# A change to a kernel

A Trainium2 kernel in Tile. Each change is traced through the code before it is run; then its result is given, and at the end why.

## The inputs

From the reference program:

~~~python
D_MODEL = 1024
BATCH = 1
SEQ = 256
DEPTH = 1
PLE_DIM = 256
HEAD_DIM = 64
D_MIX = D_MODEL
SB_HEADS = D_MIX // 2 // HEAD_DIM
RET_HEADS = D_MIX // 2 // HEAD_DIM
SB_WIDTH = SB_HEADS * HEAD_DIM
RET_WIDTH = RET_HEADS * HEAD_DIM
D_IN = 3 * SB_WIDTH + 4 * RET_WIDTH
Q_BLOCK = 128
RET_CHUNK = 128
ROPE_BASE = 10000.0
N_EXPERTS = 32
TOP_K = 4
D_EXPERT = D_MODEL
SWIGLU_LIMIT = 7.0
SWIGLU_ALPHA = 1.702
MOE_BLOCK = 128
EPS = 1e-6
DEPTH_2 = 2
CHUNK = 64
N_MIXERS = 2
N_LAYERS_A = (DEPTH_2 + 1) // 2
N_LAYERS_B = DEPTH_2 // 2
SGU_BLOCK = 128
SGU_WIDTH = 2 * D_MODEL
SGU_GROUPS = 16
SGU_GROUP_DIM = SGU_WIDTH // SGU_GROUPS
RWKV_HEAD_DIM = 64
RWKV_HEADS = D_MODEL // RWKV_HEAD_DIM
DECAY_LORA = 64
AAA_LORA = 64
MV_LORA = 32
GATE_LORA = 128
FFN_HIDDEN = 4 * D_MODEL
RMS_EPS = 1e-6
LN_EPS = 1e-5
GN_EPS = 64e-5
_drawn_inputs = setup_inputs
def setup_inputs(seed=0):
    out = dict(first_inputs(seed))
    for name, value in second_inputs(seed + 1).items():
        if name != "x":
            out[name + "_2"] = value
    return out
def setup_inputs(seed=0):
    import zlib
    import numpy as np
    out = dict(_drawn_inputs(seed))
    spreads = {}
    factors = {'sb_q_gain': 3.634,
     'sb_k_gain': 2.885,
     'b_up_gate': 5.627,
     'b_down': 6.476,
     'g_ple_norm': 8.0,
     'sgu_b_in_2': 6.988,
     'sgu_ln_g_2': 5.258,
     'sgu_ln_b_2': 8.0,
     'rwkv_w_lora_a_2': 8.0,
     'rwkv_w_lora_b_2': 8.0,
     'rwkv_a0_2': 7.311,
     'rwkv_k_k_2': 29.043,
     'rwkv_k_a_2': 5.419,
     'rwkv_ln_g_2': 6.317,
     'rwkv_ln_b_2': 28.106}
    for name, (base, spread) in spreads.items():
        noise = np.random.default_rng([zlib.crc32(name.encode()), seed]).standard_normal(out[name].shape)
        drawn = base * np.exp(spread * noise) if base else spread * noise
        out[name] = __import__('jax').numpy.asarray(drawn.astype(out[name].dtype))
    for name, factor in factors.items():
        out[name] = (out[name] * factor).astype(out[name].dtype)
    return out
~~~

## The kernel

This version passes the check below. Parts that the changes do not touch are left out, as marked.

~~~python
from contextlib import ExitStack
from itertools import chain
import numpy as np
import concourse.bass as bass
import concourse.tile as tile
from concourse import mybir
F32 = mybir.dt.float32
F32R = mybir.dt.float32r
BF16 = mybir.dt.bfloat16
I32 = mybir.dt.int32
U32 = mybir.dt.uint32
AF = mybir.ActivationFunctionType
ALU = mybir.AluOpType
AX = mybir.AxisListType
S = 256
D = 1024
KD = D // 128
NT = S // 128
EXP = 32
# ... lines 20 to 93 left out
    out, at = {}, 0
# ... lines 95 to 98 left out
def small_arrays(i):
    cols = np.concatenate([np.asarray(f(i)).reshape(n, 128) for _, n, f in col_layout()]).T
    rows = np.concatenate([np.asarray(f(i)).reshape(1, n) for _, n, f in row_layout()], axis=1)
    out = {"cols": cols, "rows": rows}
    for n, tables in enumerate(const_tables()):
        out[f"consts{n}"] = np.concatenate(list(tables.values()), axis=1)
    return {k: np.ascontiguousarray(v) for k, v in out.items()}
class Net:
    def __init__(self, tc, ctx, a):
        self.tc, self.nc, self.ctx, self.a = tc, tc.nc, ctx, a
        self.const = ctx.enter_context(tc.tile_pool(name="const", bufs=1))
        self.wp = ctx.enter_context(tc.tile_pool(name="wp", bufs=RING))
        self.res = ctx.enter_context(tc.tile_pool(name="res", bufs=1))
# ... lines 112 to 118 stand in the diff
    def pump(self):
        while self.queue:
            if self.queue[0][0] == "end":
                self.live.append((*self.queue.pop(0), None))
                continue
            room = next((r for r in self.rooms if r[1]), None)
# ... lines 125 to 128 left out
            if kind == "slot":
                self.slots.append(t)
# ... lines 131 to 133 left out
            self.live.append((kind, v, room))
# ... lines 135 to 137 left out
    def extend(self, pool, n):
        self.rooms.append([pool, n, n])
# ... lines 140 to 142 left out
    def get(self):
        _, v, room = self.live.pop(0)
        self.got.append(room)
        return v
# ... lines 147 to 157 left out
    def split(self, src, pool, tag, bufs, engine=None):
        shape = [128] + list(src.shape[1:])
        hi = pool.tile(shape, F32R, tag=tag + "h", name=tag + "h", bufs=bufs)
        lo = pool.tile(shape, F32R, tag=tag + "l", name=tag + "l", bufs=bufs)
        return self.split_to(src, hi, lo, engine)
    def split_to(self, src, hi, lo, engine=None):
        nc = self.nc
        nc.scalar.activation(out=hi, in_=src, func=AF.Copy)
        (engine or nc.vector).tensor_tensor(lo, src, hi.bitcast(F32), op=ALU.subtract)
# ... lines 167 to 170 left out
    def fill_one(self, engine=None):
        kind, w, _ = self.live[0]
# ... lines 173 to 178 left out
        self.half = 1 - self.half
# ... lines 180 to 182 left out
    def gran(self, ahead=True):
# ... lines 184 to 188 left out
    def granules(self, ctx, side="right"):
        if self.gp:
            return
        self.gp = ctx.enter_context(self.tc.tile_pool(name="gran", bufs=1, side=side))
# ... lines 193 to 202 left out
    def bank(self, tag, bufs, shape=(128, 512)):
# ... lines 204 to 206 left out
    def tp(self):
        return self.bank("tp", 2)
    def ms(self):
        return self.bank("ms", 2)
# ... lines 211 to 220 left out
    def col(self, name):
        o, n = self.coff[name]
        return self.ct[:, o : o + n]
# ... lines 224 to 227 left out
        at, width = offsets([(name, v.shape[1]) for name, v in const_tables()[n].items()])
# ... lines 229 to 234 left out
    def rstd(self, out, ssq, n, eps):
        nc = self.nc
        nc.vector.tensor_scalar(out, ssq, 1.0 / n, eps, op0=ALU.mult, op1=ALU.add)
        nc.scalar.activation(out=out, in_=out, func=AF.Sqrt)
        nc.vector.reciprocal(out=out, in_=out)
    def square(self, x, t, c):
        junk = self.small.tile([128, 512], BF16, tag="junk", name="junk", bufs=1)
        self.nc.scalar.activation(
            out=junk, in_=x[:, t, c * 512 : (c + 1) * 512], func=AF.Square, accum_out=self.ssq[:, t, c : c + 1]
        )
    def squares(self, x):
        self.ssq = self.small.tile([128, NT, 2], F32, tag="ssq", name="ssq")
        for t in range(NT):
            for c in range(2):
                self.square(x, t, c)
    def factors(self):
        ss = self.small.tile([128, NT], F32, tag="ss", name="ss")
        rs = self.small.tile([128, NT], F32, tag="rs", name="rs")
        self.nc.vector.tensor_tensor(ss, self.ssq[:, :, 0], self.ssq[:, :, 1], op=ALU.add)
        self.rstd(rs, ss, D, 1e-6)
        return rs
    def load_sqrt(self):
        d = self.small.tile([128, 1], F32, tag="sqrt", name="sqrt")
        self.nc.scalar.activation(out=d, in_=self.tab("ones")[:, 0:1], func=AF.Sqrt)
    def spread(self, rs, pool):
        nc = self.nc
        p = self.ms()
        for t in range(NT):
            d = self.small.tile([128, 128], F32, tag="diag", name="diag")
            nc.vector.tensor_scalar(d, self.tab("ident"), rs[:, t : t + 1], None, op0=ALU.mult)
            nc.tensor.matmul(p[:, t * 128 : (t + 1) * 128], self.tab("ones"), d, start=True, stop=True)
# ... lines 266 to 284 stand in the diff
        lo = pool.tile([128, KD, S], F32R, tag="xTl", name="xTl")
# ... lines 286 to 294 stand in the diff
                pp[t, c], [v[:, t * 128 : (t + 1) * 128] for v in xk], [v[:, 0, c * 512 : (c + 1) * 512] for v in w], k == 0, k == nk - 1
            )
        k0 = 0
        if begun:
            k0 = begun[0]
            begun[1](product)
        nxt = get(k0)
        for k in range(k0, nk - 2):
            w, xk, nxt = self.gran(), nxt, get(k + 1)
            for c in range(2):
                for t in range(NT):
# ... lines 306 to 315 stand in the diff
            for kk in range(2):
# ... lines 317 to 322 stand in the diff
        for k0 in range(0, KD, 4):
            for m0 in range(0, 4, 2):
                w = self.gran()
                order = [(m, kk) for m in range(2) for kk in range(4)] if k0 else [(m, kk) for kk in range(4) for m in range(2)]
                for m, kk in order:
                    k = k0 + kk
                    self.mm3(pp[m0 + m][:, :S], [v[:, kk, m * 128 : (m + 1) * 128] for v in w], [v[:, k] for v in x], k == 0, k == KD - 1)
                if k0:
                    for m in range(2):
                        finish(m0 + m, pp[m0 + m][:, :S])
                n = k0 // 2 + m0 // 2
                if n in after:
                    after[n]()
    def splitter(self, src, pool, bufs=3):
        return lambda k: self.split(src[:, k], pool, "xs", bufs)
    def add_to(self, x, scale=None):
        self.ssq = self.small.tile([128, NT, 2], F32, tag="ssq", name="ssq")
        self.load_sqrt()
        def finish(t, c, p):
            o = x[:, t, c * 512 : (c + 1) * 512]
            if scale is None:
                self.nc.vector.tensor_tensor(o, o, p, op=ALU.add)
            else:
                self.nc.vector.scalar_tensor_tensor(o, p, scale[:, t : t + 1], o, op0=ALU.mult, op1=ALU.add)
            self.square(x, t, c)
        return finish
    def mixers(self, x, xs, room):
        with ExitStack() as ctx, ExitStack() as early:
            self.granules(ctx, "left")
            mr = ctx.enter_context(self.tc.tile_pool(name="mxr", bufs=1))
            mp = early.enter_context(self.tc.tile_pool(name="mx", bufs=1, side="right"))
            def done():
                early.close()
                self.extend(room.enter_context(self.tc.tile_pool(name="more", bufs=1, side="right")), MORE)
            self._mixers(x, xs, mp, mr, done)
    def rope_tables(self, mp):
# ... lines 359 to 386 left out
        for nm, gname in (("rq", "rq_gain"), ("rk", "rk_gain")):
            tab = mp.tile([128, 2, NT, 64], F32, name="rope" + nm)
            for half in range(2):
                for i in range(2):
                    src = half if i == 0 else 1 - half
                    g = self.row(gname)[:, src * 32 : src * 32 + 32].unsqueeze(1).to_broadcast([128, NT, 32])
                    nc.vector.scalar_tensor_tensor(
                        tab[:, i, :, half * 32 : half * 32 + 32], sc[:, 1 - i], -1.0 if i and not half else 1.0, g, op0=ALU.mult, op1=ALU.mult
# ... lines 395 to 397 left out
    def _mixers(self, x, xs, mp, mr, done):
        nc = self.nc
        H, HD = 8, 64
        ident = self.tab("ident")
        flat = lambda v: v.rearrange("p h d -> p (h d)")
        z = mp.tile([128, H, 384], F32, name="z", tag="z")
        sp = mp.tile([128, H, 384], F32, name="sp", tag="sp")
        self.load_tables(1, mp)
        qT = xs.rearrange("p t (a s) -> p (t a) s", s=S).rearrange("p (m h) s -> p m h s", h=2)
# ... lines 407 to 413 stand in the diff
        rs_x = self.factors()
        rgT = mr.tile([128, 4, S], F32, name="rgT")
        raws, psum, T, V, rope = {}, {}, {}, {}, {}
        def chunk(nm):
            pp = psum[nm] = [self.acc() for t in range(NT)]
            for k0 in range(0, KD, 2):
                w = self.gran()
                for kk in range(2):
                    k = k0 + kk
                    for t in range(NT):
                        self.mm3(pp[t], [v[:, k, t * 128 : (t + 1) * 128] for v in xT], [v[:, kk] for v in w], k == 0, k == KD - 1)
                yield
        def heads(nm):
            pp = psum[nm]
            raw = mp.tile([128, NT, H, HD], F32, name="raw", tag="raw", bufs=3)
            ss = self.small.tile([128, NT * H], F32, tag="ssh", name="ssh")
            for t in range(NT):
                sq = mp.tile([128, H, HD], F32, name="sq", tag="sq", bufs=3)
                nc.scalar.activation(out=flat(sq), in_=pp[t], func=AF.Square, scale=rs_x[:, t : t + 1])
                nc.vector.tensor_reduce(out=ss[:, t * H : (t + 1) * H], in_=sq, axis=AX.X, op=ALU.add)
                nc.scalar.activation(out=flat(raw[:, t]), in_=pp[t], func=AF.Copy, scale=rs_x[:, t : t + 1])
                yield
            rs = self.small.tile([128, NT * H], F32, tag="rsh", name="rsh")
            self.rstd(rs, ss, HD, 1e-6)
            if nm[0] == "r":
                nc.vector.tensor_tensor(rs, rs, self.tab(nm + "_dec"), op=ALU.mult)
            r = raw.rearrange("p t h d -> p (t h) d")
            nc.gpsimd.tensor_tensor(r, r, rs.unsqueeze(2).to_broadcast([128, NT * H, HD]), op=ALU.mult)
# ... lines 442 to 457 left out
        def heads_T(nm):
            raw = raws[nm]
            out = T[nm] = qT if nm[1] == "q" else mp.tile([128, 4, S], F32, name="kT", tag="kT")
            for pr in range(0, 4, 2):
                pt = self.tp()
# ... lines 463 to 540 left out
        def gate(rsb):
            pp = [self.acc() for m in range(4)]
# ... lines 543 to 555 left out
        def normed(t):
# ... lines 557 to 559 left out
            rs = self.small.tile([128, H], F32, tag="grs", name="grs")
# ... lines 561 to 570 left out
        def yb_T():
            for pr in range(0, 4, 2):
                pt = self.tp()
# ... lines 574 to 586 left out
        self.together((4, chunk("rq")), (6, chain(heads_T("aq"), heads("ak"))))
        self.together((4, chunk("rk")), (12, chain(heads_T("ak"), sb_scores())), (5, heads("rq")))
# ... lines 589 to 593 left out
        self.together((4, gate(rsb)), (8, chain(sb_weights(0), sb_weights(4))))
        nc.scalar.activation(out=rgT, in_=rgT, func=AF.Silu)
        yb = mr.tile([128, NT, H, HD], F32, name="yb")
        scs = mp.tile([128, H, 384], F32, name="scs", tag="sp")
        catT = mr.tile([128, KD, S], F32, name="catT", tag="xTh")
        self.together((8, ret_scores()))
        self.load_sqrt()
        self.together((4, chain(ret_values(0), ret_values(1))))
        self.together((4, chain(sb_values(0), sb_values(2))), (6, chain(normed(0), normed(1))))
        done()
        halves = mr.tile([128, 4, 2, S], F32R, name="halves", tag="xTl")
        def get(k):
            if k == 4:
                yb_T()
            return self.split_to(catT[:, k], halves[:, k % 4, 0], halves[:, k % 4, 1])
        self.ssq = self.small.tile([128, NT, 2], F32, tag="ssq", name="ssq")
        def finish(t, c, p):
            o = x[:, t, c * 512 : (c + 1) * 512]
# ... lines 612 to 618 stand in the diff
        hT = tp_.tile([128, KD, S], F32, name="mhT")
        def evac(k, p):
            g = self.col("g_ffn")[:, k : k + 1]
            if k % 2:
# ... lines 623 to 629 stand in the diff
        gates = mp.tile([128, NT, EXP], F32, name="gates")
        mask = tp_.tile([128, NT, EXP], F32, name="mask")
        mask16 = tp_.tile([128, NT, EXP], BF16, name="mask16")
        rank = mp.tile([128, NT, EXP], F32, name="rank")
# ... lines 634 to 637 left out
        hot = tp_.tile([128, NT, 4, EXP], F32, name="hot")
        wr = self.wr.rearrange("p k e -> p (k e)")
        for t in range(NT):
            p = self.ms()
            for k in range(KD):
                nc.tensor.matmul(
                    p[:, :128], hT[:, k, t * 128 : (t + 1) * 128], wr[:, k * EXP : k * EXP + 128], start=k == 0, stop=k == KD - 1
                )
            nc.vector.scalar_tensor_tensor(lg[:, t], p[:, :EXP], rs[:, t : t + 1], self.row("b_router"), op0=ALU.mult, op1=ALU.add)
# ... lines 647 to 649 left out
        iota = self.tab("iota")[:, :EXP].unsqueeze(1).to_broadcast([128, 4, EXP])
        for t in range(NT):
            nc.vector.tensor_tensor(hot[:, t], iota, idf[:, t, 0:4].unsqueeze(2).to_broadcast([128, 4, EXP]), op=ALU.is_equal)
# ... lines 653 to 655 left out
        p = self.ms()
# ... lines 657 to 724 left out
    def onehot(self, slots, rs, engine=None):
        o = self.ma.tile([128, NT, 2, CAP], F32, name="oh", tag="oh")
        for i, (rank, e) in enumerate(slots):
            for t in range(NT):
                (engine or self.nc.gpsimd).tensor_scalar(
                    o[:, t, i], self.tab("iota"), rank[:, t, e : e + 1], rs[:, t : t + 1], op0=ALU.is_equal, op1=ALU.mult
                )
        return o.rearrange("p t i s -> p t (i s)")
    def gated_onehot(self, slots, gates, engine=None):
        g = self.ma.tile([128, NT, 2, CAP], F32, name="go", tag="go")
        for i, (rank, e) in enumerate(slots):
            for t in range(NT):
                (engine or self.nc.gpsimd).tensor_scalar(
                    g[:, t, i], self.tab("iota"), rank[:, t, e : e + 1], gates[:, t, e : e + 1], op0=ALU.is_equal, op1=ALU.mult
                )
        return g.rearrange("p t i s -> p t (i s)")
    def gather(self, o, xs, xeT):
        nc = self.nc
        for c in range(2):
            p = self.tp()
            for j in range(4):
                f0 = (4 * c + j) * 128
                for t in range(NT):
                    nc.tensor.matmul(p[:, j * 128 : (j + 1) * 128], xs[:, t, f0 : f0 + 128], o[:, t], start=t == 0, stop=t == NT - 1)
            g = self.col("g_ffn")[:, 4 * c : 4 * c + 4].unsqueeze(2).to_broadcast([128, 4, 128])
            nc.vector.tensor_tensor(xeT[:, 4 * c : 4 * c + 4], p.rearrange("p (j s) -> p j s", j=4), g, op=ALU.mult)
            yield
    def gate_T(self, go, goT):
        nc = self.nc
        p = self.tp()
        for t in range(NT):
            nc.tensor.transpose(p[:, t * 128 : (t + 1) * 128], go[:, t], self.tab("ident"))
        nc.scalar.activation(out=goT, in_=p[:, :S], func=AF.Copy)
        yield
    def slot_tiles(self):
        return self.ma.tile([128, KD, 128], F32, name="xeT", tag="xeT", bufs=2), self.ma.tile([128, S], F32, name="goT", tag="goT", bufs=2)
    def up(self, sel, xeT, pieces, between=()):
        nc = self.nc
        between = iter(between)
        banks = [self.acc() for _ in range(4)]
# ... lines 765 to 774 left out
        for _ in between:
# ... lines 776 to 783 left out
        for c in range(2):
# ... lines 785 to 787 left out
            nc.vector.tensor_scalar(g, banks[c], 7.0, None, op0=ALU.min)
            nc.scalar.activation(out=o, in_=g, func=AF.Sigmoid, scale=1.702)
            nc.vector.tensor_scalar(l, banks[2 + c], 7.0, -7.0, op0=ALU.min, op1=ALU.max)
# ... lines 791 to 793 left out
    def down(self, h, pieces):
        nc = self.nc
        hT = self.mp.tile([128, KD, 128], F32, name="hT", tag="hT")
        for c in range(2):
            p = self.tp()
            for j in range(4):
                nc.tensor.transpose(p[:, j * 128 : (j + 1) * 128], h[:, c * 512 + j * 128 :][:, :128], self.tab("ident"))
            nc.vector.tensor_copy(hT[:, 4 * c : 4 * c + 4].rearrange("p j s -> p (j s)"), p)
        banks = [self.acc() for _ in range(2)]
        for k in range(0, KD, 2):
            w = next(pieces)
            for kk in range(2):
                for c, p in enumerate(banks):
                    for i in range(2):
                        nc.tensor.matmul(
                            p[i * 64 : i * 64 + 64], hT[:, k + kk, i * CAP : (i + 1) * CAP], w[i][:, kk, c * 512 : (c + 1) * 512],
                            start=k + kk == 0, stop=k + kk == KD - 1,
                        )
        next(pieces)
        y = self.mp.tile([128, D], F32, name="y", tag="y")
        for c, p in enumerate(banks):
            nc.scalar.activation(out=y[:, c * 512 : (c + 1) * 512], in_=p, func=AF.Copy)
# ... lines 816 to 828 stand in the diff
            self.extend(room.enter_context(tc.tile_pool(name="rest", bufs=1, side="right")), REST)
            m1 = ctx.enter_context(tc.tile_pool(name="moe1", bufs=1))
            self.ma = ctx.enter_context(tc.tile_pool(name="moea", bufs=1))
            pair = lambda e: [(rank, e), (rank, e + 1)]
            with tc.tile_pool(name="moe0", bufs=1) as m0:
                steps = self.route(x, m1, m0)
                rank, gates, rs = next(steps)
                xeT, goT = self.slot_tiles()
                for _ in self.gather(self.onehot(pair(0), rs, nc.vector), xs, xeT):
                    pass
                next(steps)
            with tc.tile_pool(name="moeb", bufs=1) as mb:
                self.expert_biases(mb)
                go = self.gated_onehot(pair(0), gates)
                self.up_biases(m1, mb)
# ... lines 844 to 867 stand in the diff
                    room.close()
# ... lines 869 to 878 stand in the diff
            self.free()
            self.free()
            if n in (7, 11):
                yield None
    def overflow(self, x, xs, rank, gates, rs):
        nc, tc, a = self.nc, self.tc, self.a
        most = nc.values_load(self.most, min_val=0, max_val=S)
        with tc.If(most > CAP):
            with tc.tile_pool(name="ovf", bufs=1) as op, tc.For_i(0, EXP, 1) as e:
                re = op.tile([128, NT, 1], F32, name="re")
                ge = op.tile([128, NT, 1], F32, name="ge")
                se = op.tile([96, 1], BF16, name="se")
                nc.gpsimd.dma_start(out=re, in_=rank[:, :, bass.ds(e, 1)], allow_slow_non_contiguous=True)
                nc.gpsimd.dma_start(out=ge, in_=gates[:, :, bass.ds(e, 1)], allow_slow_non_contiguous=True)
                nc.gpsimd.dma_start(out=se, in_=self.sel16[:, bass.ds(e, 1)], allow_slow_non_contiguous=True)
                def pieces():
                    for n in range(12):
                        w = op.tile([128, PIECE], F32, tag="ow", name="ow")
                        src, nk = (a["w_up_gate"], 1) if n < 8 else (a["w_down"], 2)
                        r0 = n % 8 * nk * 128
                        w = w.rearrange("p (k n) -> p k n", k=nk)
                        nc.gpsimd.dma_start(
                            out=w, in_=src[0][bass.ds(e, 1), r0 : r0 + nk * 128].rearrange("a (k p) n -> p (a k) n", p=128)
                        )
                        yield w, w
                        if n in (7, 11):
                            yield None
                for base in range(CAP, S, 2 * CAP):
                    ps = pieces()
                    slots = []
                    for b in (base, base + CAP):
                        r = op.tile([128, NT, 1], F32, name="rb", tag="rb", bufs=2)
                        nc.gpsimd.tensor_scalar(r, re, -float(b), None, op0=ALU.add)
                        slots.append((r, 0))
                    xeT, goT = self.slot_tiles()
                    for _ in chain(self.gather(self.onehot(slots, rs), xs, xeT), self.gate_T(self.gated_onehot(slots, ge), goT)):
                        pass
                    for _ in self.combine(x, self.down(self.up([se, se], xeT, ps), ps), goT):
                        pass
    def ple_ahead(self, pool):
        nc, tc, a = self.nc, self.tc, self.a
        self.pe = pool.tile([128, NT, D], F32, name="pe")
        with tc.tile_pool(name="plea", bufs=1) as pp:
            p = pp.tile([128, NT, 256], F32, name="p")
            nc.gpsimd.dma_start(out=p, in_=a["p"][0, 0].rearrange("(t p) d -> p t d", p=128))
            pt = self.tp()
            for k in range(2):
                for t in range(NT):
                    nc.tensor.transpose(pt[:, (k * NT + t) * 128 :][:, :128], p[:, t, k * 128 : (k + 1) * 128], self.tab("ident"))
            pT = pp.tile([128, 2, S], F32, name="pT")
            nc.vector.tensor_copy(pT.rearrange("p k s -> p (k s)"), pt)
            w = self.get()
            for t in range(NT):
                for c in range(2):
                    b = self.ms()
# ... lines 934 to 937 left out
                    nc.vector.tensor_copy(self.pe[:, t, c * 512 : (c + 1) * 512], b)
            self.free()
    def ple(self, x):
        nc, tc, a = self.nc, self.tc, self.a
# ... lines 942 to 954 stand in the diff
                nc.scalar.activation(out=o, in_=b, func=AF.Sigmoid, scale=rs[:, t : t + 1])
                e = nc.gpsimd if t else nc.vector
# ... lines 957 to 969 stand in the diff
            nc.vector.tensor_tensor(rs2, rs, rs, op=ALU.mult)
            h = fp.tile([128, 32, S], F32, name="h1")
            for n in range(8):
                def finish(m, p):
# ... lines 974 to 981 stand in the diff
        self.se = res.tile([128, 16, 128], F32, name="sgu_e")
        with tc.tile_pool(name="sguw", bufs=1) as sp:
            ws = sp.tile([128, 16, 128], F32, name="ws")
            nc.gpsimd.dma_start(out=ws, in_=a["sgu_w_s_2"][0].rearrange("g i j -> i g j"))
            nc.vector.memset(ws[0:64, :, 64:128], 0.0)
            nc.gpsimd.dma_start(out=self.se, in_=a["sgu_b_s_2"][0:1].partition_broadcast(128).rearrange("p a g i -> p (a g) i"))
            for g in range(0, 16, 4):
                p = self.tp()
# ... lines 990 to 992 left out
            for g in range(0, 16, 4):
                p = self.ms()
                nc.tensor.matmul(p, self.tab("ones"), self.wsT[:, g : g + 4].rearrange("p g i -> p (g i)"), start=True, stop=True)
                for j in range(4):
                    nc.vector.scalar_tensor_tensor(
                        self.se[:, g + j], p[:, j * 128 : (j + 1) * 128], self.col("sgu_b")[:, g + j : g + j + 1], self.se[:, g + j],
# ... lines 999 to 1004 left out
            in_=self.a["sgu_b_in_2"][:, 2048:].partition_broadcast(128).rearrange("p a n -> p (a n)"),
        )
    def sgu(self, x):
        nc, tc, a = self.nc, self.tc, self.a
# ... lines 1009 to 1022 stand in the diff
                    nc.vector.bn_stats(out=st[:, t, c], in_=o)
            mv = sp.tile([128, NT, 2], F32, name="mv")
            rv = sp.tile([128, NT], F32, name="rv")
            for t in range(NT):
# ... lines 1027 to 1032 left out
            rsb = self.spread(rs, sp)
            for n in range(4):
                def finish(m, p):
                    m += 4 * n
                    z = sp.tile([128, S], F32, tag="gate", name="gate", bufs=3)
                    nc.vector.tensor_tensor(z, p, rsb, op=ALU.mult)
                    nc.scalar.activation(out=u[:, m], in_=z, func=AF.Gelu, bias=self.col("sgu_bu")[:, m : m + 1])
                self.chunk_W(xT, finish)
            def gated(g):
                p = self.ms() if g % 2 else self.tp()
                for t in range(NT):
                    nc.tensor.matmul(p[:, t * 128 : (t + 1) * 128], v[:, t, g * 128 : (g + 1) * 128], self.wsT[:, g], start=True, stop=True)
                s = sp.tile([128, NT, 128], F32, tag="gate", name="gate", bufs=3)
                nc.vector.scalar_tensor_tensor(
                    s, p[:, :S].rearrange("p (t i) -> p t i", t=NT), self.col("sgu_g")[:, g : g + 1],
                    self.se[:, g].unsqueeze(1).to_broadcast([128, NT, 128]), op0=ALU.mult, op1=ALU.add,
                )
                nc.vector.tensor_tensor(u[:, g], u[:, g], s.rearrange("p t i -> p (t i)"), op=ALU.mult)
                return self.split(u[:, g], sp, "xs", 3)
            ahead = [gated(0), gated(1)]
            def get(k):
# ... lines 1054 to 1060 stand in the diff
            self._rwkv(x, rp, gc, ctx)
        self.give(7)
    def _rwkv(self, x, rp, gc, ctx):
        nc, tc, a = self.nc, self.tc, self.a
        NCH, C, HP = 4, 64, 8
        ident = self.tab("ident")
        small, col = self.small, self.col
        mm = nc.tensor.matmul
        left, right, late = ExitStack(), ExitStack(), ExitStack()
# ... lines 1070 to 1081 left out
        tiles = [self.scratch() for _ in range(7)]
# ... lines 1083 to 1087 left out
        rm2 = right.enter_context(tc.tile_pool(name="rm2", bufs=1, side="right"))
        rm = left.enter_context(tc.tile_pool(name="rm", bufs=1))
# ... lines 1090 to 1094 left out
        lo = rm.tile([128, 2 * S], F32, name="lo")
# ... lines 1096 to 1104 left out
        mu = col("mu")
        rs = self.factors()
        diag = []
        for t in range(NT):
            diag.append(small.tile([128, 128], F32, tag="diag", name="diag"))
            nc.vector.tensor_scalar(diag[t], ident, rs[:, t : t + 1], None, op0=ALU.mult)
# ... lines 1111 to 1113 left out
        def halves(ks, to, engine):
            hi, rest = to[0][:, ks], to[1][:, ks]
            nc.scalar.activation(out=hi, in_=xm[:, ks], func=AF.Copy)
            engine.tensor_tensor(rest, xm[:, ks], hi.bitcast(F32), op=ALU.subtract)
        def ready(k):
            mixed(1, k)
            halves(slice(k, k + 1), xA, nc.vector)
        def evac(k, p):
            nc.scalar.activation(out=hT[:, k, 1:], in_=p, func=AF.Copy, scale=col("nmix")[:, 8 + k : 9 + k])
# ... lines 1123 to 1129 stand in the diff
        nc.vector.tensor_tensor(
            bonus, self.tab("bsel").unsqueeze(1).to_broadcast([128, HP, 2]), col("r_k").unsqueeze(2).to_broadcast([128, HP, 2]), op=ALU.mult
        )
        nc.gpsimd.memset(lo, 0.0)
# ... lines 1134 to 1138 left out
        def gate_mix(k):
            nc.scalar.activation(out=xg[:, k], in_=xx[:, k], func=AF.Copy, scale=mu[:, 40 + k : 41 + k])
            nc.gpsimd.tensor_tensor(xg[:, k], xg[:, k], hT[:, k, 1:], op=ALU.add)
        def lora_a():
            p = self.ms()
# ... lines 1144 to 1149 left out
            nc.scalar.activation(out=lo[64:128, S:], in_=p[64:128, :S], func=AF.Copy)
            nc.scalar.activation(out=lo[0:64, :S], in_=p[0:64, :S], func=AF.Tanh)
        def lora_b(m):
            p = self.acc()
            mm(p, lb[:, m * 128 : (m + 1) * 128], lo, start=True, stop=True)
            nc.scalar.activation(out=cum[:, m], in_=p[:, :S], func=AF.Sigmoid, bias=col("w0")[:, m : m + 1])
            nc.scalar.activation(out=kka[:, m], in_=p[:, S:], func=AF.Sigmoid, bias=col("a0")[:, m : m + 1])
# ... lines 1157 to 1169 left out
        squares = {}
        def key(m, p):
            if m % 2 == 0:
                squares[m] = rm2.tile([128, 2, S], F32, name="sqk", tag="sqk", bufs=4)
# ... lines 1174 to 1195 left out
        def half(n, f):
# ... lines 1197 to 1339 left out
        def factors(i):
            f = tiles[1][:, 1024 + i % 2 * 512 :][:, :512].rearrange("p (m s) -> p m s", m=2)
            nc.gpsimd.tensor_tensor(f, r[:, 2 * i : 2 * i + 2], k2[:, 2 * i : 2 * i + 2], op=ALU.mult)
            for j in range(2):
                g, m = (2 * i + j) // 4, (2 * i + j) % 4
                for c in range(NCH):
                    o = c * 8 + m * 2
                    mm(pb[g * 64 : g * 64 + 64, o : o + 2], f[:, j, c * C : (c + 1) * C], bonus[:, 2 * i + j], start=True, stop=True)
# ... lines 1348 to 1411 left out
        def maps(c):
            br, be = blk[c % 2], blk[2 + c % 2]
            last = c == NCH - 1
# ... lines 1415 to 1429 left out
            def total(g, j0):
# ... lines 1431 to 1433 left out
                for j in range(2):
                    m = 4 * g + j0 + j
                    kt = kz[:, 1 + m * NCH + c]
                    lo, hi = (kt, sel) if g == 0 else (sel, kt)
# ... lines 1438 to 1479 left out
        def normed(c, h0=0, n=8):
# ... lines 1481 to 1484 left out
            rs = small.tile([128, 8], F32, tag="grs", name="grs")
# ... lines 1486 to 1498 left out
        def turned(c):
            p = self.tp()
            for j in range(4):
                nc.tensor.transpose(p[:, j * 128 : (j + 1) * 128], Y[:, c, j * 128 : (j + 1) * 128], ident)
            p4 = p.rearrange("p (j g t) -> p g j t", j=4, g=2)
            for g in range(2):
                nc.scalar.activation(out=yT[:, 4 * g : 4 * g + 4, c * C : (c + 1) * C], in_=p4[:, g], func=AF.Copy)
            yield
        first, out = maps(0), values_out()
        for _ in range(2):
            next(first)
        for _ in range(4):
# ... lines 1511 to 1522 left out
        before = normed(c - 1)
# ... lines 1524 to 1526 left out
        xp = ctx.enter_context(tc.tile_pool(name="ro", bufs=1))
        xs = [[xp.tile([128, S], F32R, name=f"xs{k}{i}") for i in range(2)] for k in range(KD)]
        def operand(k, t, engine=None):
            ts = slice(t * 128, t * 128 + 128)
            return self.split_to(yT[:, k, ts], *[v[:, ts] for v in xs[k]], engine)
        ahead = 3
        for _ in range(2):
            self.fill_one(nc.gpsimd)
        self.together((2, before))
        for k in range(ahead):
            operand(k, 0, nc.gpsimd)
        w = [self.grans.pop(0) for _ in range(2)]
        last = [normed(c, h0, 4) for h0 in (0, 4)]
        self.together((4, last[0]))
        self.fill_one(nc.gpsimd)
        w.append(self.grans.pop(0))
        self.together((4, last[1]))
        def begun(product):
            for t in range(NT):
                if t:
                    self.together((1, turned(c - 1)), (1, turned(c)))
                    for k in range(ahead):
                        operand(k, t)
                for k in range(ahead):
                    for n in range(2):
                        product(t, n, k, w[k], xs[k])
        def get(k):
# ... lines 1554 to 1560 stand in the diff
            first = first[0] if first else 0
            steps += [(first + (1 - first) * i / n, j) for i in range(n)]
        for _, j in sorted(steps):
            next(streams[j][1])
# ... lines 1565 to 1567 left out
    def final(self, x, out):
        nc = self.nc
        rs = self.factors()
        for c in range(2):
            cs = slice(c * 512, (c + 1) * 512)
            nc.vector.scalar_tensor_tensor(x[:, 0, cs], x[:, 0, cs], rs[:, 0:1], self.fg[:, cs], op0=ALU.mult, op1=ALU.mult)
            nc.scalar.activation(out=x[:, 1, cs], in_=x[:, 1, cs], func=AF.Copy, scale=rs[:, 1:2])
# ... lines 1575 to 1577 left out
def pieces_T(w, nk=2):
    return [("T", w[r : r + nk * 128].rearrange("(k p) n -> p k n", p=128)) for r in range(0, w.shape[0], nk * 128)]
# ... lines 1580 to 1603 left out
def all_pieces(a):
# ... lines 1605 to 1609 left out
    ffn = [pieces_C(a["ffn_w1_2"][i], "W") + pieces_T(a["ffn_w2_2"][i]) for i in range(2)]
# ... lines 1611 to 1617 left out
def network(tc, a, out):
    with ExitStack() as ctx, tc.manual_schedule():
# ... lines 1620 to 1625 left out
        with ExitStack() as gc:
            with ExitStack() as c:
                mx = c.enter_context(tc.tile_pool(name="moex", bufs=1))
                xs = mx.tile([128, NT, D], F32, name="xs")
# ... lines 1630 to 1641 left out
            with tc.tile_pool(name="fin", bufs=1) as fp:
# ... lines 1643 to 1660 left out
~~~

## The check

Each version is built for the chip and then run in the instruction-level simulator with its race detector on. The run must end, and the outputs must be finite and agree with the reference within bounds. A version can fail by a data race, a semaphore race, a deadlock, NaN or inf, wrong values, a read of memory that it has not written, or a refusal by the build. The simulator fills memory that was never written with NaN and refuses most reads of bytes that still belong to an earlier tile. Tile gives a tile its slot at its first write; tiles of one tag take their slots in the order in which the code first writes them, while other ready work may be reordered; a deadlock over slots is found when the kernel is built. The race detector takes semaphore waits and drains, with what follows from them, as order. Queue order serves between TensorE's matmuls and transposes, except in the row-tile case below; on another engine it does not order a compute instruction's write after an earlier compute instruction's read, whatever the distance. It also counts as data races, when nothing orders them, two engines on one PSUM bank and 32-partition quadrant, reads included; two matmuls from different row tiles of one tiling mode into one bank and quadrant; and two Pool instructions in which different Q7 cores both read or both write the same 16 partitions, the cores being counted from each operand's start partition. A wait on an engine's compute instruction covers its earlier compute instructions. Most reads of SBUF or PSUM bytes last written under another tensor's name are refused, padding included.

## Change 1, to the kernel above

~~~diff
--- before.py
+++ after.py
@@ -112,7 +112,7 @@
         self.small = ctx.enter_context(tc.tile_pool(name="small", bufs=2))
         self.ps = ctx.enter_context(tc.tile_pool(name="ps", bufs=1, space=bass.MemoryType.PSUM))
         self.queue, self.live, self.slots, self.rooms = [], [], [], [[self.wp, RING, RING]]
-        self.gp, self.grans, self.half, self.got = None, [], 0, []
+        self.gp, self.grans, self.half, self.got, self.ahead = None, [], 0, [], None
     def stream(self, pieces):
         self.queue += pieces
         self.pump()
@@ -266,19 +266,27 @@
         out = pool.tile([128, S], F32, tag="rsb", name="rsb")
         nc.scalar.activation(out=out, in_=p[:, :S], func=AF.Copy)
         return out
-    def to_T(self, x, evac, scale=None):
-        banks = [self.tp(), self.tp(), self.ms(), self.ms()]
+    def turn(self, x, n, scale=None):
+        banks = [self.ms(), self.ms()] if n else [self.tp(), self.tp()]
         for i, pt in enumerate(banks):
-            for n in range(2):
+            for j in range(2):
                 for t in range(NT):
-                    o, v = pt[:, (n * NT + t) * 128 :][:, :128], x[:, t, (4 * n + i) * 128 :][:, :128]
+                    o, v = pt[:, (j * NT + t) * 128 :][:, :128], x[:, t, (4 * n + 2 * j + i) * 128 :][:, :128]
                     if scale:
                         self.nc.tensor.matmul(o, v, scale[t], start=True, stop=True)
                     else:
                         self.nc.tensor.transpose(o, v, self.tab("ident"))
-        for n in range(2):
+        return banks
+    def turned(self, banks, n, evac):
+        for j in range(2):
             for i, pt in enumerate(banks):
-                evac(4 * n + i, pt[:, n * S : (n + 1) * S])
+                evac(4 * n + 2 * j + i, pt[:, j * S : (j + 1) * S])
+    def turn_ahead(self, x):
+        self.ahead = self.turn(x, 0)
+    def halves_T(self, x, evac):
+        banks, self.ahead = self.ahead or self.turn(x, 0), None
+        self.turned(banks, 0, evac)
+        return lambda: self.turned(self.turn(x, 1), 1, evac)
     def to_T3(self, x, gain, pool):
         nc = self.nc
         hi = pool.tile([128, KD, S], F32R, tag="xTh", name="xTh")
@@ -286,9 +294,8 @@
         def evac(k, p):
             nc.scalar.activation(out=hi[:, k], in_=p, func=AF.Copy, scale=gain[:, k : k + 1])
             nc.vector.scalar_tensor_tensor(lo[:, k], p, gain[:, k : k + 1], hi[:, k].bitcast(F32), op0=ALU.mult, op1=ALU.subtract)
-        self.to_T(x, evac)
-        return hi, lo
-    def proj_T(self, get, nk, finish, begun=None):
+        return (hi, lo), self.halves_T(x, evac)
+    def proj_T(self, get, nk, finish, begun=None, then=None):
         pp = {(t, c): self.acc() for c in range(2) for t in range(NT)}
         def product(t, c, k, w, xk):
             self.mm3(
@@ -306,10 +313,12 @@
                     product(t, c, k, w, xk)
         last = [(nk - 2, self.gran(), nxt), (nk - 1, self.gran(False), get(nk - 1))]
         for t, c, n in ((0, 0, 0), (1, 0, 0), (0, 1, 0), (0, 0, 1), (1, 0, 1), (1, 1, 0), (0, 1, 1), (1, 1, 1)):
+            if then and n and t and c:
+                then()
             product(t, c, *last[n])
             if n:
                 finish(t, c, pp[t, c])
-    def chunk_T(self, x):
+    def chunk_T(self, x, after={}):
         pp = [self.acc() for t in range(NT)]
         for k0 in range(0, KD, 2):
             w = self.gran()
@@ -317,6 +326,8 @@
                 k = k0 + kk
                 for t in range(NT):
                     self.mm3(pp[t], [v[:, k, t * 128 : (t + 1) * 128] for v in x], [v[:, kk] for v in w], k == 0, k == KD - 1)
+                if k in after:
+                    after[k]()
         return pp
     def chunk_W(self, x, finish, after={}):
         pp = [self.acc() for m in range(4)]
@@ -407,7 +418,8 @@
         nc.gpsimd.memset(qT, 0.0)
         sbq = mp.tile([128, 1], F32, name="sbq")
         nc.vector.tensor_scalar(sbq, self.col("sbq"), 0.125, None, op0=ALU.mult)
-        xT = self.to_T3(x, self.col("g_mix"), mr)
+        xT, late = self.to_T3(x, self.col("g_mix"), mr)
+        late()
         self.fill()
         self.load_sqrt()
         self.squares(x)
@@ -612,7 +624,7 @@
             nc.vector.tensor_tensor(o, o, p, op=ALU.add)
             self.square(x, t, c)
             nc.gpsimd.tensor_copy(xs[:, t, c * 512 : (c + 1) * 512], o)
-        self.proj_T(get, KD, finish)
+        self.proj_T(get, KD, finish, then=lambda: self.turn_ahead(x))
     def route(self, x, mp, tp_):
         nc = self.nc
         ident = self.tab("ident")
@@ -623,7 +635,7 @@
                 nc.scalar.activation(out=hT[:, k], in_=p, func=AF.Copy, scale=g)
             else:
                 nc.vector.tensor_scalar(hT[:, k], p, g, None, op0=ALU.mult)
-        self.to_T(x, evac)
+        self.halves_T(x, evac)()
         rs = mp.tile([128, NT], F32, name="mrs")
         nc.vector.tensor_copy(rs, self.factors())
         lg = tp_.tile([128, NT, EXP], F32, name="lg")
@@ -816,13 +828,13 @@
         return y
     def combine(self, x, y, goT):
         nc = self.nc
-        for t in range(NT):
-            for c in range(2):
+        for c in range(2):
+            for t in range(NT):
                 p = self.ms()
                 nc.tensor.matmul(p, goT[:, t * 128 : (t + 1) * 128], y[:, c * 512 : (c + 1) * 512], start=True, stop=True)
                 o = x[:, t, c * 512 : (c + 1) * 512]
                 nc.vector.tensor_tensor(o, o, p, op=ALU.add)
-            yield
+                yield
     def moe(self, x, xs, room, opened, aside={}):
         nc, tc, a = self.nc, self.tc, self.a
         with ExitStack() as ctx:
@@ -844,24 +856,29 @@
                 first = self.down_biases(x, gates, mb)
                 next(first)
             self.mp = ctx.enter_context(tc.tile_pool(name="moe", bufs=1))
-            wait = None
+            more = ()
+            def prepared(e):
+                xeT, goT = self.slot_tiles()
+                oh, go = self.onehot(pair(e), rs), self.gated_onehot(pair(e), gates)
+                return (xeT, goT), chain(self.gather(oh, xs, xeT), self.gate_T(go, goT))
             for e in range(0, EXP, 2):
-                between = [] if e else [self.gate_T(go, goT)]
-                if wait:
-                    between.append(self.combine(x, *wait))
+                between = [more] if e else [self.gate_T(go, goT), first]
+                if e + 2 < EXP:
+                    if e + 4 < EXP:
+                        nxt, steps = prepared(e + 2)
+                        between.append(steps)
                 else:
-                    between.append(first)
-                nxt = None
-                if e + 2 < EXP:
-                    nxt = self.slot_tiles()
-                    oh, go = self.onehot(pair(e + 2), rs), self.gated_onehot(pair(e + 2), gates)
-                    between += [self.gather(oh, xs, nxt[0]), self.gate_T(go, nxt[1])]
+                    for _ in more:
+                        pass
+                    self.overflow(x, xs, rank, gates, rs)
+                    (xeT, goT), steps = prepared(e)
+                    for _ in steps:
+                        pass
                 pieces = self.pair_pieces()
                 sel = [self.sel16[:, e + i : e + i + 1] for i in range(2)]
                 h = self.up(sel, xeT, pieces, chain(*between))
-                wait = (self.down(h, pieces), goT)
-                if nxt:
-                    xeT, goT = nxt
+                more = self.combine(x, self.down(h, pieces), goT)
+                xeT, goT = nxt
                 if e == 8:
                     self.withdraw()
                 if e == 10:
@@ -869,10 +886,11 @@
                     opened()
                 if e in aside:
                     aside[e]()
-            for _ in self.combine(x, *wait):
-                pass
+            for _ in range(3):
+                next(more)
+            self.turn_ahead(x)
+            next(more)
             self.fill()
-            self.overflow(x, xs, rank, gates, rs)
     def pair_pieces(self):
         for n in range(12):
             yield self.get(), self.get()
@@ -942,13 +960,10 @@
         with ExitStack() as ctx:
             pp = ctx.enter_context(tc.tile_pool(name="ple", bufs=1))
             self.granules(ctx)
-            xT = self.to_T3(x, self.col("g_ple"), pp)
+            xT, late = self.to_T3(x, self.col("g_ple"), pp)
             self.fill()
-            self.load_sqrt()
-            self.squares(x)
-            rs = self.factors()
-            self.ssq = self.small.tile([128, NT, 2], F32, tag="ssq", name="ssq")
             gate = pp.tile([128, NT, D], F32, name="gate")
+            rs = None
             def finish(t, c, b):
                 cs = slice(c * 512, (c + 1) * 512)
                 o = gate[:, t, cs]
@@ -957,13 +972,23 @@
                 e.tensor_tensor(o, o, self.pe[:, t, cs], op=ALU.mult)
                 nc.vector.tensor_tensor(x[:, t, cs], x[:, t, cs], o, op=ALU.add)
                 self.square(x, t, c)
-            self.proj_T(lambda k: [v[:, k] for v in xT], KD, finish)
-    def ffn(self, x, gain):
+            def get(k):
+                nonlocal rs
+                if k == 1:
+                    late()
+                if k == 2:
+                    self.load_sqrt()
+                    self.squares(x)
+                    rs = self.factors()
+                    self.ssq = self.small.tile([128, NT, 2], F32, tag="ssq", name="ssq")
+                return [v[:, k] for v in xT]
+            self.proj_T(get, KD, finish, then=lambda: self.turn_ahead(x))
+    def ffn(self, x, gain, then=None):
         nc, tc = self.nc, self.tc
         with ExitStack() as ctx:
             fp = ctx.enter_context(tc.tile_pool(name="ffn", bufs=1))
             self.granules(ctx)
-            xT = self.to_T3(x, gain, fp)
+            xT, late = self.to_T3(x, gain, fp)
             self.fill()
             rs = self.factors()
             rs2 = fp.tile([128, NT], F32, name="rs2")
@@ -974,8 +999,8 @@
                     r = fp.tile([128, S], F32, tag="relu", name="relu", bufs=3)
                     nc.scalar.activation(out=r, in_=p, func=AF.Relu)
                     nc.vector.tensor_tensor(h[:, 4 * n + m], r, r, op=ALU.mult)
-                self.chunk_W(xT, finish)
-            self.proj_T(self.splitter(h, fp), 32, self.add_to(x, rs2))
+                self.chunk_W(xT, finish, {} if n else {0: late})
+            self.proj_T(self.splitter(h, fp), 32, self.add_to(x, rs2), then=then)
     def sgu_consts(self, res):
         nc, tc, a = self.nc, self.tc, self.a
         self.wsT = res.tile([128, 16, 128], F32, name="wsT")
@@ -1009,14 +1034,14 @@
         with ExitStack() as ctx:
             sp = ctx.enter_context(tc.tile_pool(name="sgu", bufs=1))
             self.granules(ctx)
-            xT = self.to_T3(x, self.col("nmix")[:, 0:8], sp)
+            xT, late = self.to_T3(x, self.col("nmix")[:, 0:8], sp)
             self.fill()
             rs = self.factors()
             u = sp.tile([128, 16, S], F32, name="u")
             v = sp.tile([128, NT, 2048], F32, name="v")
             st = sp.tile([128, NT, 4, 6], F32, name="st")
             for c in range(4):
-                for t, p in enumerate(self.chunk_T(xT)):
+                for t, p in enumerate(self.chunk_T(xT, {} if c else {1: late})):
                     o = v[:, t, c * 512 : (c + 1) * 512]
                     nc.vector.scalar_tensor_tensor(o, p, rs[:, t : t + 1], self.vb[:, c], op0=ALU.mult, op1=ALU.add)
                     nc.scalar.activation(out=o, in_=o, func=AF.Gelu)
@@ -1054,7 +1079,7 @@
                 if k + 2 < 16:
                     ahead.append(gated(k + 2))
                 return ahead.pop(0)
-            self.proj_T(get, 16, self.add_to(x))
+            self.proj_T(get, 16, self.add_to(x), then=lambda: self.turn_ahead(x))
     def rwkv(self, x, gc):
         with ExitStack() as ctx:
             rp = ctx.enter_context(self.tc.tile_pool(name="rk", bufs=1))
@@ -1123,7 +1148,9 @@
             nc.gpsimd.tensor_tensor(xx[:, k], hT[:, k, :S], hT[:, k, 1:], op=ALU.subtract)
             if k > 1:
                 ready(k - 2)
-        self.to_T(x, evac, diag)
+        banks = [self.turn(x, n, diag) for n in range(2)]
+        for n in range(2):
+            self.turned(banks[n], n, evac)
         for k in (6, 7):
             ready(k)
         nc.vector.tensor_scalar(ka1, col("k_a"), -1.0, 1.0, op0=ALU.mult, op1=ALU.add)
@@ -1554,7 +1581,7 @@
             for t in range(NT):
                 operand(k, t)
             return xs[k]
-        self.proj_T(get, KD, self.add_to(x), (ahead, begun))
+        self.proj_T(get, KD, self.add_to(x), (ahead, begun), lambda: self.turn_ahead(x))
     def together(self, *streams):
         steps = []
         for j, (n, _, *first) in enumerate(streams):
~~~

### Trace

1. Hunks in order.
 - `__init__`: adds `self.ahead = None`.
 - `to_T` is replaced by `turn` (tp banks for n=0, ms banks for n=1), `turned`, `turn_ahead` and `halves_T`.
 - `to_T3` returns `(hi, lo)` plus a closure for k 4 to 7. `proj_T` gains `then`, `chunk_T` gains `after`.
 - `_mixers`: `late()` at once, and `then` on its last projection.
 - `route`: `halves_T(x, evac)()`.
 - `combine`: c is now the outer loop, with four yields.
 - `moe`: `prepared`, overflow moved before pair 30, and `turn_ahead` between the third and fourth step of the last combine.
 - `ple`: late half in `get(1)`, norms in `get(2)`, `then`.
 - `ffn`: late after the first granule. `sgu`: late after k=1, `then`.
 - `_rwkv`: both halves turned with `diag`, `then` on its projection.

2. Indices of `turn`/`turned`. Each bank takes `(j * NT + t) * 128`, so j=0 fills columns 0..255 and j=1 fills 256..511, t inside. `turned` reads `pt[:, j * S : (j + 1) * S]`, the same columns. The feature block is `4 * n + 2 * j + i` on both sides. For n=0, bank 0 holds 0 and 2 and bank 1 holds 1 and 3; evacuation runs 0,1,2,3. For n=1 it runs 4,5,6,7. In `_rwkv` `evac` calls `ready(k - 2)` and needs ascending k, which it gets. Each region is written once with start, so no partial sum exists that a cleared written-bit could damage.

3. Is x final where `turn_ahead` reads it? It reads blocks 0..3, features 0..511, thus c=0 of both t. In `proj_T` the order is (0,0,1), (1,0,1), (1,1,0), (0,1,1), (1,1,1). The condition `then and n and t and c` holds only at (1,1,1). By then `finish(0,0)`, `finish(1,0)` and `finish(0,1)` have been traced. The transposes therefore depend on finished writes of c=0, and those depend on earlier matmuls only. TensorE stalls there, but no cycle arises, and the values read are final: `finish(1,1)` writes columns 512..1023, which `turn(x, 0)` does not read.

4. Slots of tp. `turn_ahead` holds both of the two tp slots until the next `halves_T`. Any `tp()` in between would wait on readers traced later, a deadlock. Pairs:
 - `_mixers` to `route`: the last user is `yb_T` in `get(4)`, before `then`. `moe` opens pools and calls `route`, whose printed opening reaches `halves_T` without a `tp()`.
 - `moe` to `ple`: after `turn_ahead` come one combine step on ms and `fill`; `ple` goes straight to `to_T3`.
 - `sgu` to `ffn`: `gated` alternates ms and tp, but `get(15)` is called while `last` is built, so gated(15) precedes `then`.
 - `_rwkv` to `ffn`: the local `turned(c)` uses tp inside `begun`, before the loop.
 - `ffn` to `_rwkv`: `then` defaults to None and no call site of `ffn` changes in the diff, so nothing is held when the scaled turn asks for all four banks.
 
 `ple_ahead` and `sgu_consts` use `tp()`; their call sites are in the left-out lines 1630 to 1641. Whether one lies between `ple` and `sgu` cannot be read. An `aside` call, even at e=30, would precede `turn_ahead`.

5. Does any holder go stale? `halves_T` evaluates `self.ahead or self.turn(x, 0)` and stores None. Every turn ahead meets one `halves_T`: route, ple, sgu, ffn, ffn. The first `_mixers` call finds None and turns normally. In `moe` x changes after route, but route's copy is consumed first.

6. Late halves: who writes k 4 to 7 before a read? In `ple`, `nxt = get(0)`; the loop at k=0 calls `get(1)`, so `late()` is traced before the product of k=0; k=4 comes later. In `sgu`, `chunk_T` with c=0 calls `after[1]` after k=1, and k=4 belongs to the third granule. In `ffn`, the number is `k0 // 2 + m0 // 2`, 0 for the first granule with kk 0..3; k0=4 follows. x is unmodified throughout all three, since its first write is a `finish` of the projection. Later chunks pass `{}`. The two ms slots are free: `late` reads them out itself.

7. `ple` norms. `rs = None` in `ple`, `nonlocal rs` in `get`, and `finish` reads it at the end. `get(2)` runs at trip k=1, so rs is set. `squares(x)` makes one ssq tile, `factors` reads it, then a second is made; small has two slots, and `finish` fills the second fully for sgu.

8. `moe` loop by hand.
 - e=0: `more = ()`, between = gate_T, first, then prepared(2). `nxt` is set.
 - e=2: between = combine(0), then gather and gate_T for 4. goT has two slots: goT(4) takes the slot of goT(0), whose combine stands earlier in the chain. From pair 2 on the oh and go tiles, with one slot each, are consumed before the next pair.
 - e=26: prepared(28). e=28: the inner test fails; `xeT, goT = nxt` repeats 28's pair, which is not used again.
 - e=30: `more` (combine of 28) is drained, overflow runs, prepared(30) runs fully, then `up`. `between = [more]` is exhausted and harmless.
 
 `between` at a middle trip has 4+2+1 steps; `for _ in between` in `up` drains any rest. `down` is called eagerly and `y` has one slot: its combine is drained within the next `up`, before the next `down`, and before overflow's `down`.

9. Overflow at e=30. It adds tokens beyond CAP for all experts, with rank and gates unchanged, before pair 30's base slots are added; addition order alters only rounding. It uses slot tiles, tp, ms, acc, all idle after the drain. Its pool `ovf` opens in the same nested scopes as at the end, since `room.close()` came at e=10. Weight pieces in flight were written before the If and are read after; their slots need no reader inside it. Tile generates the waits around the block.

10. End of `moe`. Three `next(more)` perform (c0,t0), (c0,t1), (c1,t0); `turn_ahead` reads c0; the fourth `next` performs (c1,t1) and stops at its yield, so no StopIteration. With the older t-outer order c0 of t=1 would have come third anyway; now c0 is ready after two. Overflow is no longer behind this turn, so x is final.

11. Engine rules. All turns read SBUF fp32 and write PSUM. `turn` with `diag` is the old matmul. The evacuations on ScalarE and VectorE of one bank conflict only if unordered; the Trainium skill's PSUM page says any two engines on one bank and quadrant must be kept apart, and Tile's bank-level dependencies order that. Pool touches no new PSUM.

12. Weighing. No printed line yields a fault. The riskiest access is the held tp pair with its early read of x; it closes with `if then and n and t and c` and, in `moe`, with the c-outer combine and overflow moved ahead. What remains is an unseen `tp()` call between two layers, which would show as a slot deadlock. The forecast is a pass.

Verdict before the run: it passes the check (chance of passing: 84 in 100).

### Result

The version passed the check.

## Why change 1 passed

A near version deadlocked:

~~~text
DeadlockException: Deadlock detected!
Tile xeT_5214 (needed by I-5188, BassTileConditionalBlock from kernel.py::902) is waiting for a slot of tag 'xeT' (without tag= or offset=, a tile's tag is its name) of pool 'moea' (bufs=2); only 1 of that tag's slots is held (by xeT_4925), but this control-flow block can't start until as many are free as its body uses.
If the tiles on a line above must be live at the same time, raise bufs= for their tag or give some of them another tag.
  line 1682, in kernel: with tile.TileContext(nc) as tc:
~~~

From that version to this one:

~~~diff
--- before.py
+++ after.py
@@ -857,24 +857,27 @@
                 next(first)
             self.mp = ctx.enter_context(tc.tile_pool(name="moe", bufs=1))
-            wait = None
+            more = ()
+            def prepared(e):
+                xeT, goT = self.slot_tiles()
+                oh, go = self.onehot(pair(e), rs), self.gated_onehot(pair(e), gates)
+                return (xeT, goT), chain(self.gather(oh, xs, xeT), self.gate_T(go, goT))
             for e in range(0, EXP, 2):
-                between = [] if e else [self.gate_T(go, goT)]
-                if e + 2 == EXP:
-                    for _ in self.combine(x, *wait):
+                between = [more] if e else [self.gate_T(go, goT), first]
+                if e + 2 < EXP:
+                    if e + 4 < EXP:
+                        nxt, steps = prepared(e + 2)
+                        between.append(steps)
+                else:
+                    for _ in more:
                         pass
                     self.overflow(x, xs, rank, gates, rs)
-                else:
-                    between.append(self.combine(x, *wait) if e else first)
-                nxt = None
-                if e + 2 < EXP:
-                    nxt = self.slot_tiles()
-                    oh, go = self.onehot(pair(e + 2), rs), self.gated_onehot(pair(e + 2), gates)
-                    between += [self.gather(oh, xs, nxt[0]), self.gate_T(go, nxt[1])]
+                    (xeT, goT), steps = prepared(e)
+                    for _ in steps:
+                        pass
                 pieces = self.pair_pieces()
                 sel = [self.sel16[:, e + i : e + i + 1] for i in range(2)]
                 h = self.up(sel, xeT, pieces, chain(*between))
-                wait = (self.down(h, pieces), goT)
-                if nxt:
-                    xeT, goT = nxt
+                more = self.combine(x, self.down(h, pieces), goT)
+                xeT, goT = nxt
                 if e == 8:
                     self.withdraw()
@@ -884,9 +887,8 @@
                 if e in aside:
                     aside[e]()
-            last = self.combine(x, *wait)
             for _ in range(3):
-                next(last)
+                next(more)
             self.turn_ahead(x)
-            next(last)
+            next(more)
             self.fill()
     def pair_pieces(self):
~~~

The fragile place is the overflow block now standing before the last pair. Its `tc.If` body calls `self.slot_tiles()`, and `xeT` has `bufs=2`. The message states the rule: a control-flow block starts only when as many slots are free as its body uses. Held: one `xeT`; with one of two held the block could not start, so its body uses both.

In the near version, trip e=28 still ran `nxt = self.slot_tiles()` and the gather for pair 30. Its reader, `up` of trip 30, is traced after `self.overflow(...)`. The block therefore needed a slot that only later code could release; `xeT_4925` is likely that tile.

Here `if e + 4 < EXP` is false at e=28, so nothing is prepared. At e=30, `for _ in more` drains pair 28's combine, the last reader of its `goT`, and its `xeT` was read in `up(28)`. Overflow then runs, and only afterwards `(xeT, goT), steps = prepared(e)`. Both slots of each tag can be free when the block starts. The near version gave no program, so nothing of it reached a chip.

The trace in hindsight. The forecast was right. Steps 8 and 9 decided it: no preparation at e=28, the drain, overflow, then `prepared(30)`, with slot tiles idle. They did not state that a block waits for all the slots its body uses, and step 12 ranked the held `tp` pair as the greater risk. Recounted: 4+2+1 steps in `between`, five turns ahead and five consumers, the last combine's three steps plus one. Step 4 left open unseen calls of `ple_ahead` and `sgu_consts`; the pass settles that no slot deadlock arises there. Step 9's remark on weight pieces in flight rested on left-out pump lines.

To carry over. When a control-flow block is moved in front of work already prepared, list each tag its body allocates and check that no tile of that tag written before the block has its last reader after it, if the body needs every slot.
